# A change to a kernel

A Trainium2 kernel in raw Bass. Each change is traced through the code before it is run; then its result is given, and at the end why.

## The inputs

From the reference program:

~~~python
D_MODEL = 1024
BATCH = 1
SEQ = 512
DEPTH = 1
MEM_LEN = 256
FOX_HEADS = 8
FOX_HEAD_DIM = 64
DSA_HEADS = 8
DSA_HEAD_DIM = 64
IDX_HEADS = 8
IDX_DIM = 64
MEM_HEADS = 4
MEM_HEAD_DIM = 128
BRANCH_WIDTH = 512
N_BRANCHES = 3
D_FF = 2816
ROPE_THETA = 10000.0
Q_BLOCK = 128
TOPK_MAX = 256
EPS = 1e-6
SPLIT_SIZES = (
    BRANCH_WIDTH, BRANCH_WIDTH, BRANCH_WIDTH,
    FOX_HEADS,
    BRANCH_WIDTH, DSA_HEAD_DIM, DSA_HEAD_DIM,
    IDX_HEADS * IDX_DIM, IDX_DIM, IDX_HEADS,
    BRANCH_WIDTH,
    N_BRANCHES * D_MODEL,
)
SPLIT_POINTS = tuple(int(v) for v in np.cumsum(SPLIT_SIZES)[:-1])
D_IN = int(sum(SPLIT_SIZES))
HEAD_DIM = 64
N_HEADS_A = 8
N_KV_A = 2
N_HEADS_B = 8
N_KV_B = 2
WIDTH_A = N_HEADS_A * HEAD_DIM
WIDTH_B = N_HEADS_B * HEAD_DIM
MIX_WIDTH = WIDTH_A + WIDTH_B
WINDOW = 128
GRID_W = 64
D_FF_2 = ((8 * D_MODEL + 3 * 256 - 1) // (3 * 256)) * 256
IN_COLS = (N_HEADS_A + 2 * N_KV_A + N_HEADS_B + 2 * N_KV_B) * HEAD_DIM
def setup_inputs(seed=0):
    out = dict(first_inputs(seed))
    for name, value in second_inputs(seed + 1).items():
        if name != "x":
            out[name + "_2"] = value
    return out
def setup_inputs(seed=0):
    import zlib
    import numpy as np
    out = dict(_drawn_inputs(seed))
    spreads = {}
    factors = {'ffn1_norm': 3.6,
     'mix_norm': 3.261,
     'mem_norm': 8.0,
     'fox_q_norm': 8.0,
     'fox_k_norm': 8.0,
     'dsa_q_norm': 8.0,
     'dsa_k_norm': 8.0,
     'mem_q_norm': 8.0,
     'mem_k_norm': 8.0,
     'ffn2_norm': 5.041,
     'sink_b_2': 64.0,
     'norm_mix_pre_2': 7.77,
     'q_norm_a_2': 8.0,
     'k_norm_a_2': 8.0,
     'group_norm_a_2': 8.0,
     'group_norm_b_2': 8.0,
     'norm_mix_post_2': 8.0,
     'norm_ffn_pre_2': 8.0,
     'norm_ffn_post_2': 8.0}
    for name, (base, spread) in spreads.items():
        noise = np.random.default_rng([zlib.crc32(name.encode()), seed]).standard_normal(out[name].shape)
        drawn = base * np.exp(spread * noise) if base else spread * noise
        out[name] = __import__('jax').numpy.asarray(drawn.astype(out[name].dtype))
    for name, factor in factors.items():
        out[name] = (out[name] * factor).astype(out[name].dtype)
    return out
~~~

## The kernel

This version passes the check below. Parts that the changes do not touch are left out, as marked.

~~~python
from contextlib import ExitStack
import concourse.bass as bass
from concourse import mybir
ALU = mybir.AluOpType
ACT = mybir.ActivationFunctionType
AX = mybir.AxisListType
F32 = mybir.dt.float32
F32R = mybir.dt.float32r
I32 = mybir.dt.int32
P = 128
D = 1024
S = 512
MEM = 256
FF = 2816
HD = 64
KC = D // P
FT = FF // P
TT = S // P
MT = MEM // P
TOPK = 128
TOP_ROUNDS = TOPK // 8
# ... lines 22 to 26 left out
HEADS = 8
# ... lines 28 to 36 left out
C_ID, C_ONE, C_BLK, C_ROT, C_CAUSAL, C_UP, C_LOW, C_FREQ, C_SIGN = (
# ... lines 38 to 55 left out
SPL = 2
def two_blocks(nc, t, out):
    ctx = ExitStack()
    with ctx:
# ... lines 60 to 62 left out
        def at(name, shape, addr, dt=F32):
            return nc.alloc_sbuf_tensor_at(name, shape, dt, offset=addr)
        def size(shape):
# ... lines 66 to 88 left out
        sink = place("sink", [P, HEADS])
        sink_now = place("sink_now", [P, 8])
        best8 = place("best8", [P, TT, 8])
        work_at = top[0]
# ... lines 93 to 99 stand in the diff
        blk64 = const[:, C_BLK:C_BLK + P]
        rot = const[:, C_ROT:C_ROT + P]
        base = top[0]
        u_at = base
        u_hi = at("u_hi", [P, KC, S], u_at, F32R)
        u_lo = at("u_lo", [P, KC, S], u_at + 16384, F32R)
        o_at = u_at + 32768
        x_at = o_at + 24576
        s_at = x_at + 24576
# ... lines 109 to 115 left out
        oT = at("oT", [P, 12, S], o_at)
# ... lines 117 to 119 left out
        dq = at("dq", [P, 4, S], x_at + 8192)
        ik = at("ik", [P, S], x_at + 16384)
        dk = at("dk", [P, S], x_at + 18432)
        dvT = at("dvT", [P, S], x_at + 20480)
        c_sum = at("c_sum", [32 + HEADS, S], x_at + 22528, F32R)
        m_tok = at("m_tok", [P, MT, D], s_at)
# ... lines 126 to 132 stand in the diff
                      ("vh", [P, nk, ncol]), ("vl", [P, nk, ncol]),
# ... lines 134 to 152 stand in the diff
        o_lo = at("o_lo", [P, 12, S], x_at, F32R)
        mix_lo = at("mix_lo", [P, KC, S], u_at + 24576, F32R)
        mix_hi = at("mix_hi", [P, KC, S], u_at + 24576 + 16384, F32R)
        o2T = at("o2T", [P, KC, S], a_at)
# ... lines 157 to 173 left out
        c_dram = nc.dram_tensor("forget_sums", (2, HEADS, S), F32, kind="Internal").ap()
        bank = [ctx.enter_context(nc.psum_tensor(f"bank{i}", [P, S], F32)) for i in range(8)]
        raw_loaded = [sem(f"raw_loaded{i}") for i in range(RAW)]
        c_stored = sem("c_stored")
# ... lines 178 to 181 left out
        ld_const, ld_gain, ld_x, ld_pos, ld_mem, ld_tab, ld_sink, ld_c = (
# ... lines 183 to 188 left out
        n_sq, n_acc, n_std, n_rec, n_t, n_hi, n_lo = (
            sem("n_" + n) for n in ("sq", "acc", "std", "rec", "t", "hi", "lo"))
        f_silu, f_prod, f_hi, f_lo, f_out = (sem("f_" + n) for n in ("silu", "prod", "hi", "lo", "out"))
        h_sq, h_raw, h_sum, h_std, h_rec, h_out = (
            sem("h_" + n) for n in ("sq", "raw", "sum", "std", "rec", "out"))
        r_raw, r_rot, r_cos, r_sin, r_out = (sem("r_" + n) for n in ("raw", "rot", "cos", "sin", "out"))
        s_hi, s_lo = sem("s_hi"), sem("s_lo")
        v_raw, v_t = sem("v_raw"), sem("v_t")
        a_s, a_max, a_neg, a_shift, a_t, a_e, a_pl, a_pv, a_o, a_den, a_rec, a_out, a_sink = (
            sem("a_" + n) for n in ("s", "max", "neg", "shift", "t", "e", "pl", "pv", "o", "den", "rec", "out", "sink"))
        iw_t, iw_ready, fg, fg_a, c_ready, c_one = (
            sem(n) for n in ("iw_t", "iw_ready", "fg", "fg_a", "c_ready", "c_one"))
# ... lines 201 to 226 left out
            def panel(u, slot, w, a):
                unit(u, slot, raw_as(slot, KC), cols(w, a))
# ... lines 229 to 342 left out
        R_PREP, R_IQ, R_DQ, R_B2 = 0, 2, 6, 10
        RR_PREP, RR_MEM, RR_FOX, RR_B2 = 0, 2, 6, 10
        S_MEM, S_FOX, S_IDX, S_DSA, S_B2 = 0, 12, 24, 29, 35
        VR_PREP, VR_MEM, VR_FOX, VR_B2 = 0, 1, 5, 9
        VT_MEM, VT_FOX, VT_DSA, VT_B2 = 0, 4, 8, 9
        A_MEM, A_FOX, A_DSA, A_B2 = (0, 0, 0, 0, 0), (16, 8, 8, 4, 4), (48, 40, 40, 12, 8), (80, 72, 72, 20, 12)
        def done_before(base, per, i):
            return tuple(a + b * i for a, b in zip(base, per))
        def causal(qt):
# ... lines 352 to 356 left out
        def memory(qt):
            return 0, MT
        def q_blocks(keys, kb):
            q = [i for i in range(TT) if keys(i)[0] <= kb < keys(i)[1]]
            return q[0], q[-1] + 1
        def pair(st, keys, q=None, extra=None, extra_t=None, sinks=None):
            r = (slice(0, HD), slice(HD, P))
# ... lines 364 to 369 stand in the diff
            for h, job in enumerate(heads):
                nk = job["keys"](TT - 1)[1]
                for kb in range(nk):
                    steps.append((h, kb, kb, len(steps), n))
                    n += 1
                if job["sink"] is not None:
                    steps.append((h, nk, None, len(steps), n))
            return steps
        def last_step(steps, h):
# ... lines 379 to 389 stand in the diff
                return [(ident_r[:], masks_r[:, 0, :], 0, P)]
            return [(ident_r[:], topmask[:, qt, 0:hi * P], 0, hi * P)]
        def dsa_extra_t(e, kb, q0, q1):
            return [(topmask[:, qt, kb * P:(kb + 1) * P] if qt else masks_r[:, 0, :], ident_r[:],
                     (qt - q0) * P, (qt - q0 + 1) * P) for qt in range(q0, q1)]
        def band(q, e, qt, lo, hi):
# ... lines 396 to 401 left out
            return m + [(q[r, qt * P:(qt + 1) * P], bst["kl"][r, lo * P:hi * P], 0, (hi - lo) * P)]
        def band_t(e, kb, q0, q1):
            m = []
            if kb > q0:
                m.append((masks_r[:, 1, :], ident_r[:], 0, P))
# ... lines 407 to 417 stand in the diff
            b2_heads += pair(bst, window, q=q2[2 * k + 1], extra=lambda *a, k=k: band(q2[2 * k + 1][0], *a),
                             extra_t=band_t, sinks=2 * k)
        S_BANKS, T_BANKS, O_BANKS, DEN_BANK = (0, 1), (2, 3, 4), (6, 7), 5
# ... lines 421 to 423 left out
        def _(pe):
            def unit_mm(u, outs, rhs_hi, rhs_lo, n=S, per=None, before=None):
                slot = per[0] if per else 0
                pe.wait_ge(split_ready, u + 1)
                for c in range(KC):
                    if before:
                        before(c)
                    wh = w_hi[:, slot, c * P:(c + 1) * P]
                    wl = w_lo[:, slot, c * P:(c + 1) * P]
                    pe.matmul(outs[:, 0:n], wh, rhs_hi[:, c, :], start=(c == 0), stop=False)
                    pe.matmul(outs[:, 0:n], wh, rhs_lo[:, c, :], start=False, stop=False)
                    last = pe.matmul(outs[:, 0:n], wl, rhs_hi[:, c, :], start=False, stop=(c == KC - 1))
                last.then_inc(unit_done, 1)
            def panel(u, slot, b, rhs, before=None):
                unit_mm(u, bank[b], rhs[0], rhs[1], per=(slot,), before=before)
            def amid(c0, *steps):
                def before(c):
                    if c == c0:
                        for step in steps:
                            step()
                return before
            U = (u_hi, u_lo)
            def norm_sum(ni, n=S, groups=1):
                per = KC // groups
                for c in range(KC):
                    pe.wait_ge(n_sq, ni * KC + c + 1)
                    pe.matmul(bank[c // per][:, 0:n], ones, W[c % 2][:, 0:n], start=(c % per == 0),
                              stop=(c % per == per - 1)).then_inc(n_acc, 1)
            def norm_wait(ni):
                def before(c):
# ... lines 454 to 489 left out
            def head_sum(i, b, sq, m, n=S):
                pe.wait_ge(h_sq, i + 1)
                pe.matmul(bank[b][:, 0:n], m, sq[:, 0:n], start=True, stop=True).then_inc(h_sum, 1)
            def rotate(b, src):
                pe.matmul(bank[b][:], rot, src, start=True, stop=True).then_inc(r_rot, 1)
            def values(i_raw, b, src, n=TT):
                pe.wait_ge(v_raw, i_raw + 1)
                for kb in range(n):
                    last = pe.transpose(bank[b][:, kb * P:(kb + 1) * P], src[:, kb * P:(kb + 1) * P], ident)
                last.then_inc(v_t, 1)
            def attend(done, heads):
                s0, t0, b0, h0 = done[:4]
                steps = steps_of(heads)
                def scores(h, qt):
# ... lines 504 to 513 left out
                    for i, (lhs, rhs, c0, c1) in enumerate(sums):
                        last = pe.matmul(o[:, c0:c1], lhs, rhs, start=i == 0, stop=i == len(sums) - 1)
                    last.then_inc(a_s, 1)
                def scores_t(h, i, kb, t):
                    job = heads[h]
                    q0, q1 = q_blocks(job["keys"], kb) if kb is not None else (0, TT)
# ... lines 520 to 532 left out
                    if i == 0:
                        pe.wait_ge(a_shift, h0 + h + 1)
                    pe.matmul(o, ones_r[:], shift[:, h % 2, q0 * P:q1 * P], start=kb is None, stop=True).then_inc(a_t, 1)
                def values_mm(h, i, kb, b):
                    job = heads[h]
                    st, keys = job["st"], job["keys"]
                    nk = keys(TT - 1)[1]
                    q0, q1 = q_blocks(keys, kb)
                    c = slice(q0 * P, q1 * P)
                    o = bank[O_BANKS[h % 2]]
                    if kb == 0 and h >= 2:
                        pe.wait_ge(a_o, h0 + h - 1)
                    pe.wait_ge(a_pl, b0 + b + 1)
                    slot = b % nk
                    ph, pl = st["ph"][:, slot, c], st["pl"][:, slot, c]
                    vh, vl = st["vh"][:, kb, job["v"]], st["vl"][:, kb, job["v"]]
                    ragged_first, ragged_last = kb == 0 and q1 < TT, kb == nk - 1 and q0 > 0
                    if ragged_first:
                        pe.matmul(o[:], zero_r[:], st["kh"][:], start=True, stop=False)
                    pe.matmul(o[:, c], vh, ph, start=kb == 0 and not ragged_first, stop=False)
                    pe.matmul(o[:, c], vh, pl, start=False, stop=False)
                    last = pe.matmul(o[:, c], vl, ph, start=False, stop=kb == nk - 1 and not ragged_last)
# ... lines 555 to 560 stand in the diff
                for qt in range(TT):
                    scores(0, qt)
                for x, (h, i, kb, t, b) in enumerate(steps):
                    scores_t(h, i, kb, t)
                    if h + 1 < len(heads) and i < TT // 2:
# ... lines 566 to 575 left out
            for c in range(KC):
                for i in range(TT):
                    last = pe.transpose(bank[c][:, i * P:(i + 1) * P], x_tok[:, i, c * P:(c + 1) * P], ident)
                last.then_inc(xt_done, 1)
# ... lines 580 to 588 left out
            for k in range(4):
                pe.wait_ge(n_std, N_MIX + 1)
                panel(U_PREP + k, k % SPL, k, U, norm_wait(N_MIX) if k == 0 else None)
            head_sum(H_PREP, 4, W[0], blk64)
            pe.wait_ge(r_raw, RR_PREP + 2)
            rotate(6, W[2])
            for i in range(TT):
                last = pe.transpose(bank[5][:, i * HD:(i + 1) * HD], W[7][0:HD, i * P:(i + 1) * P], ident[0:HD, 0:HD])
            last.then_inc(iw_t, 1)
# ... lines 598 to 600 left out
            pe.wait_ge(r_out, R_PREP + 2)
            pe.wait_ge(iw_ready, 1)
            pe.wait_ge(v_raw, VR_PREP + 1)
            for c in range(KC):
                for i in range(MT):
                    last = pe.transpose(bank[c][:, i * P:(i + 1) * P], m_tok[:, i, c * P:(c + 1) * P], ident)
                last.then_inc(mt_done, 1)
# ... lines 608 to 648 stand in the diff
                        pe.wait_ge(g_sig, 4 * i + k - 3)
                    panel(U_GATE + 4 * i + k, k % SPL, 2 + k, U, hooks[k])
            def index_score(head, qt):
                i, e = head // 2, head % 2
                if e == 0 and qt == 1:
                    pe.wait_ge(s_lo, S_IDX + 2 + i)
# ... lines 655 to 661 left out
                pe.matmul(b, ist["ql"][r, i, q], ist["kh"][r, k], start=False, stop=True).then_inc(ix_s, 1)
            def index_head(head):
                def before(c):
# ... lines 665 to 667 left out
            pe.wait_ge(a_o, A_DSA[3])
            gates(0, True, [index_head(k) for k in range(4)])
            gates(1, False, [index_head(4 + k) for k in range(4)])
            with pe.Fori(2, 6) as i:
                gates(i, False, (None, amid(3, lambda: head_sum(H_DQ + i - 2, 6, W[4], blk64)), None, None))
                pe.wait_ge(h_out, H_DQ + i - 1)
                pe.wait_ge(r_out, R_DQ + i - 2)
                rotate(7, dq[:, bass.ds(i - 2, 1), :].rearrange("p a n -> p (a n)"))
# ... lines 676 to 687 stand in the diff
                    k = 6 * it + kk
                    n = BRANCH_ORDER[kk % 3]
                    slot = kk % SPL
                    if not first or kk >= 3:
# ... lines 692 to 695 left out
                    for half in range(2):
                        o = bank[2 * n + half][:]
                        for c in range(4):
# ... lines 699 to 702 left out
                            last = pe.matmul(o, w_lo[:, slot, a:a + P], o_hi[:, oc, :], start=False, stop=(c == 3))
                    last.then_inc(unit_done, 1)
# ... lines 705 to 722 left out
            def key_head(i, first):
                u = U_B2 + 8 * i
                h, r, rr, s, vr = H_B2 + 3 * i, R_B2 + 6 * i, RR_B2 + 3 * i, S_B2 + 8 * i, VR_B2 + 2 * i
                pe.wait_ge(a_o, A_B2[3] + 8 * i)
                panel(u, 0, 2, U, norm_wait(N_PRE) if first else None)
# ... lines 728 to 786 left out
        def _(act):
            def copy(out_, in_, s, **kw):
                act.activation(out_, in_, ACT.Copy, **kw).then_inc(s, 1)
# ... lines 790 to 824 left out
            def head_std(i, b, sq, width, n=S):
                act.wait_ge(h_sum, i + 1)
                act.activation(sq[:, 0:n], bank[b][:, 0:n], ACT.Sqrt, scale=1.0 / width, bias=EPS).then_inc(h_std, 1)
# ... lines 828 to 833 left out
            def attend(done, heads, put):
                s0, t0, b0, h0, g0 = done
                steps = steps_of(heads)
                def exps(h, i, kb, t, b):
                    job = heads[h]
                    o = bank[T_BANKS[t % 3]]
                    act.wait_ge(a_t, t0 + t + 1)
                    if kb is None:
                        r, k = job["rows"], job["sink"]
                        act.activation(sink_e[r], o[r, :], ACT.Exp, bias=sink_now[r, k:k + 1]).then_inc(a_e, 1)
                        return
                    nk = job["keys"](TT - 1)[1]
                    q0, q1 = q_blocks(job["keys"], kb)
                    c = slice(q0 * P, q1 * P)
                    if b >= nk:
                        act.wait_ge(a_pv, b0 + b - nk + 1)
                    act.activation(job["st"]["ph"][:, b % nk, c], o[:, 0:(q1 - q0) * P], ACT.Exp)
                    if b >= 3:
                        act.wait_ge(a_pl, b0 + b - 2)
                    act.activation(prob[b % 3][:, c], o[:, 0:(q1 - q0) * P], ACT.Exp).then_inc(a_e, 1)
                def output(h):
# ... lines 855 to 863 stand in the diff
                for x in range(len(steps) + PV_LAG + 1):
                    if x < len(steps):
                        exps(*steps[x])
                    if x - PV_LAG - 1 in ends:
                        output(ends[x - PV_LAG - 1])
            def value_high(vt, b, st):
                act.wait_ge(v_t, vt + 1)
                for e in range(2):
                    last = act.activation(st["vh"][:, :, 2 * e * HD:(2 * e + 1) * HD],
                                          bank[b][:].rearrange("p (k n) -> p k n", k=TT)[:, :, e * HD:(e + 1) * HD],
                                          ACT.Copy)
                last.then_inc(s_hi, 1)
# ... lines 876 to 885 left out
            for row, name in ((G_FQ, "fox_q_norm"), (G_FK, "fox_k_norm"), (G_DQ, "dsa_q_norm"), (G_DK, "dsa_k_norm"),
                              (G_QA, "q_norm_a_2"), (G_KA, "k_norm_a_2")):
                for h in range(2):
                    act.dma_start(gain_rows[row:row + 1, h * HD:(h + 1) * HD], t[name]).then_inc(ld_gain, 16)
# ... lines 890 to 893 left out
            act.dma_start(sink[:], t["sink_b_2"].to_broadcast([P, HEADS])).then_inc(ld_sink, 16)
# ... lines 895 to 917 left out
            act.activation(iw_tok[:], bank[5][:, 0:TT * HD].rearrange("p (i n) -> p i n", i=TT)[:, :, 32:32 + HEADS],
                           ACT.Copy, scale=float(HEADS ** -0.5 * HD ** -0.5)).then_inc(iw_ready, 1)
# ... lines 920 to 927 left out
            for part in range(2):
                act.dma_start(c_dram[part], c_sum[32 * part:32 * part + HEADS, :].bitcast(F32)).then_inc(c_stored, 16)
            squares(N_MEM, mT, lambda c: act.wait_ge(m_ready, c + 1), MEM)
# ... lines 931 to 940 stand in the diff
                value_copy(u + 2, 4, W[4], MEM)
# ... lines 942 to 979 stand in the diff
                copy(ist["qh"][:, i, :], iq[:, i, :], s_hi)
            def gate(i, k):
                act.wait_ge(unit_done, U_GATE + 4 * i + k + 1)
# ... lines 983 to 992 left out
            act.wait_ge(a_out, A_DSA[4])
            with act.Fori(2, 6) as i:
                act.wait_ge(h_out, H_DQ + i - 2)
                act.activation(W[4], dq[:, bass.ds(i - 2, 1), :].rearrange("p a n -> p (a n)"), ACT.Square).then_inc(h_sq, 1)
                gate(i, 0)
                head_std(H_DQ + i - 2, 6, W[4], HD)
                for k in range(1, 4):
                    gate(i, k)
            act.wait_ge(r_out, R_DQ + 4)
# ... lines 1002 to 1013 stand in the diff
            act.wait_ge(o_split, 3)
            with act.Fori(0, 4) as i:
                for k in range(2):
                    m = 2 * i + k
                    act.wait_ge(b_add, 4 * i + 3 + k)
                    act.activation(mix_hi[:, m, :], W[3 * k], ACT.Copy).then_inc(b_hi, 1)
# ... lines 1020 to 1029 left out
            def key_head(i, first):
# ... lines 1031 to 1033 left out
                act.wait_ge(a_out, A_B2[4] + 4 * i)
# ... lines 1035 to 1040 left out
                def high(k):
                    act.wait_ge(r_out, r + k + 1)
# ... lines 1043 to 1081 left out
        def _(dve):
# ... lines 1083 to 1089 left out
                def low(c):
                    dve.wait_ge(n_hi, SPLITS[ni] * KC + c + 1)
                    dve.tensor_tensor(lo[:, c, :], W[4 + c % 2][:, 0:n], hi[:, c, :].bitcast(F32),
                                      ALU.subtract).then_inc(n_lo, 1)
# ... lines 1094 to 1131 left out
            def rope(j, src, b, cos, sin, tmp, dst_):
                if src is dst_:
                    dve.wait_ge(r_rot, j + 1)
                dve.tensor_tensor(dst_, src, cos, ALU.mult).then_inc(r_cos, 1)
                if not isinstance(j, int) or j:
                    dve.wait_ge(r_out, j)
# ... lines 1138 to 1141 left out
                dve.tensor_tensor(dst_, dst_, tmp, ALU.add).then_inc(r_out, 1)
            def low(i, dst_, src, hi):
                dve.wait_ge(s_hi, i + 1)
                dve.tensor_tensor(dst_, src, hi.bitcast(F32), ALU.subtract).then_inc(s_lo, 1)
            def attend(done, heads, put, sink0=0):
                s0, t0, b0, h0, g0 = done
                steps = steps_of(heads)
                sunk = [h for h, job in enumerate(heads) if job["sink"] is not None]
                def maxes(h, qt):
                    lo, hi = heads[h]["keys"](qt)
# ... lines 1152 to 1155 left out
                def diagonal(h):
# ... lines 1157 to 1164 left out
                    for qt in range(TT):
                        last = dve.tensor_scalar(shift[:, h % 2, qt * P:(qt + 1) * P], ident, neg[:, h % 2, qt:qt + 1],
                                                 None, ALU.mult)
                    last.then_inc(a_shift, 1)
                def low_part(h, i, kb, t, b):
                    job = heads[h]
                    nk = job["keys"](TT - 1)[1]
                    q0, q1 = q_blocks(job["keys"], kb)
                    c = slice(q0 * P, q1 * P)
                    dve.wait_ge(a_e, t0 + t + 1)
# ... lines 1175 to 1181 stand in the diff
                        dve.wait_ge(a_e, t0 + max(x[3] for x in steps if x[0] == last) + 1)
                        dve.tensor_tensor(den, den, sink_e, ALU.add).then_inc(a_den, 1)
                        dve.wait_ge(a_den, k)
                    dve.reciprocal(inverse, den).then_inc(a_rec, 1)
                    dve.wait_ge(a_rec, g0 + g + 1)
                    o = put(slice(0, P), g)
                    dve.tensor_tensor(o, o, inverse, ALU.mult).then_inc(a_out, 1)
# ... lines 1189 to 1196 stand in the diff
                        maxes(h + 1, 2 * i)
                        maxes(h + 1, 2 * i + 1)
                    if h + 1 < len(heads) and i == TT // 2:
                        diagonal(h + 1)
                    if 1 <= x <= len(steps) and steps[x - 1][2] is not None:
                        low_part(*steps[x - 1])
                    if x - PV_LAG - 2 in ends:
                        output(ends[x - PV_LAG - 2])
            def value_low(i, st, b):
                dve.wait_ge(s_hi, i + 1)
                for e in range(2):
                    c = slice(2 * e * HD, (2 * e + 1) * HD)
                    last = dve.tensor_tensor(st["vl"][:, :, c],
                                             bank[b][:].rearrange("p (k n) -> p k n", k=TT)[:, :, e * HD:(e + 1) * HD],
                                             st["vh"][:, :, c].bitcast(F32), ALU.subtract)
                last.then_inc(s_lo, 1)
            def value_ones(st):
                dve.memset(st["vh"][:, :, HD:2 * HD].bitcast(F32), 1.0)
                dve.memset(st["vl"][:, :, HD:2 * HD].bitcast(F32), 0.0)
# ... lines 1216 to 1243 left out
            last.then_inc(gain_ready, 1)
# ... lines 1245 to 1278 left out
            dve.wait_ge(r_raw, RR_PREP + 1)
# ... lines 1280 to 1290 left out
            dve.tensor_tensor_scan(e, W[6][0:HEADS], z, 0.0, ALU.mult, ALU.add).then_inc(fg, 1)
            dve.wait_ge(fg, 5)
            dve.tensor_copy(c_sum[0:HEADS, :], e).then_inc(c_ready, 1)
# ... lines 1294 to 1324 stand in the diff
            def index_pair(i, first):
                for k in range(6):
                    e, qt = k // 3, 1 + k % 3
# ... lines 1328 to 1345 left out
            def top_round(r):
                for qt in range(1, TT):
                    dve.max(best8[:, qt, :], score[:, qt, 0:(qt + 1) * P]).then_inc(tk_max, 1)
                for qt in range(1, TT):
                    sc = score[:, qt, 0:(qt + 1) * P]
                    dve.reg_mov(found, (TT - 1) * r + qt)
                    dve.wait_ge(ix_acc, 24)
                    dve.wait_ge(tk_max, found)
                    dve.match_replace(sc, best8[:, qt, :], sc, TAKEN).then_inc(tk_rep, 1)
                dve.reg_mov(found, (TT - 1) * r + 2 * (TT - 1))
                dve.wait_ge(ix_acc, 24)
# ... lines 1357 to 1378 stand in the diff
                dve.tensor_tensor(o_lo[:, c, :], oT[:, c, :], o_hi[:, c, :].bitcast(F32), ALU.subtract).then_inc(o_split, 1)
            def mixed(mp, first):
                if not first:
# ... lines 1382 to 1409 left out
            def key_head(i):
# ... lines 1411 to 1414 left out
                def low_of(k):
                    hi, lo = ((ast["kh"], ast["kl"]), (bst["kh"], bst["kl"]), *q2)[k]
                    dve.wait_ge(s_hi, s + k + 1)
                    if k in (3, 5):
                        dve.scalar_tensor_tensor(out=lo[:], in0=rtmp[:, k, :], scalar=float(HD ** -0.5),
                                                 in1=hi[:].bitcast(F32), op0=ALU.mult, op1=ALU.subtract).then_inc(s_lo, 1)
# ... lines 1421 to 1512 left out
~~~

## The check

Each version is built for the chip and then run in the instruction-level simulator with its race detector on. The run must end, and the outputs must be finite and agree with the reference within bounds. A version can fail by a data race, a semaphore race, a deadlock, NaN or inf, wrong values, a read of memory that it has not written, or a refusal by the build. The simulator fills memory that was never written with NaN and refuses most reads of bytes that still belong to an earlier tile. The race detector takes semaphore waits and drains, with what follows from them, as order. Queue order serves between TensorE's matmuls and transposes, except in the row-tile case below; on another engine it does not order a compute instruction's write after an earlier compute instruction's read, whatever the distance. It also counts as data races, when nothing orders them, two engines on one PSUM bank and 32-partition quadrant, reads included; two matmuls from different row tiles of one tiling mode into one bank and quadrant; and two Pool instructions in which different Q7 cores both read or both write the same 16 partitions, the cores being counted from each operand's start partition. A wait on an engine's compute instruction covers its earlier compute instructions. Most reads of SBUF or PSUM bytes last written under another tensor's name are refused, padding included.

## Change 1, to the kernel above

~~~diff
--- before.py
+++ after.py
@@ -93,7 +93,6 @@
         work = place("work", [P, 10, S])
         W = [work[:, i, :] for i in range(10)]
         shift = at("shift", [P, 2, S], work_at + 5 * 2048, F32R)
-        q_second = (at("q_second_h", [P, S], work_at + 2048, F32R), at("q_second_l", [P, S], work_at + 2 * 2048, F32R))
         den, sink_e, inverse, prob = W[3], W[2], W[4], W[7:10]
         ident = const[:, C_ID:C_ID + P]
         ones = const[:, C_ONE:C_ONE + P]
@@ -126,7 +125,7 @@
         mT = at("mT", [P, KC, MEM], s_at + 8192)
         m_hi = at("m_hi", [P, KC, MEM], s_at + 16384, F32R)
         m_lo = at("m_lo", [P, KC, MEM], s_at + 24576, F32R)
-        def staging(tag, a, nk, ncol, queries=True):
+        def staging(tag, a, nk, ncol, queries=True, share={}):
             kw = nk * P
             names = (("qh", [P, S]), ("ql", [P, S])) if queries else ()
             names += (("kh", [P, kw]), ("kl", [P, kw]),
@@ -134,19 +133,30 @@
                       ("ph", [P, nk, S]), ("pl", [P, nk, S]))
             d = {}
             for n, shape in names:
+                if n in share:
+                    d[n] = share[n]
+                    continue
                 d[n] = at(tag + n, shape, a, F32R)
                 a += size(shape)
             return d, a
         mst, e_at = staging("m_", s_at + 32768, MT, P)
         assert e_at <= s_at + 49152
+        probs = {n: mst[n] for n in ("ph", "pl")}
+        mst2, m_end = staging("m2_", s_at, MT, P, share=probs)
+        assert m_end <= s_at + 8192
         fst, e_at = staging("f_", s_at, TT, 3 * HD)
-        c_q = at("c_q", [4, 2, S], e_at, F32R)
-        c_k = at("c_k", [4, 2, S], e_at + 4096, F32R)
-        assert e_at + 8192 <= s_at + 49152
+        probs = {n: fst[n] for n in ("ph", "pl")}
+        fst2, e_at = staging("f2_", e_at, TT, 3 * HD, share=probs)
+        assert e_at <= s_at + 49152
+        c_q = at("c_q", [36, 2, S], o_at + 8192, F32R)
+        c_k = at("c_k", [36, 2, S], o_at + 8192 + 4096, F32R)
         sig = at("sig", [P, 24, S], s_at)
         i_at = s_at + 14 * 2048
         ist = {n: at("i_" + n, [P, S], i_at + 2048 * k, F32R) for k, n in enumerate(("kh", "kl"))}
         ist["qh"], ist["ql"] = (at("i_q" + n, [P, 4, S], i_at + 4096 + 8192 * k, F32R) for k, n in enumerate("hl"))
+        q_later = [(at(f"d_qh{k}", [P, S], a, F32R), at(f"d_ql{k}", [P, S], b, F32R))
+                   for k, a, b in ((1, work_at + 2048, work_at + 2 * 2048), (2, x_at + 16384, x_at + 20480),
+                                   (3, x_at + 22528, work_at))]
         dst, e_at = staging("d_", u_at, TT, 3 * HD)
         assert e_at <= o_at
         o_hi = at("o_hi", [P, 12, S], u_at, F32R)
@@ -364,6 +374,8 @@
             return [{"st": st, "keys": keys, "q": q or (st["qh"], st["ql"]), "rows": r[e], "den": r[1 - e],
                      "v": slice(e * HD, e * HD + P), "e": e, "extra": extra, "extra_t": extra_t,
                      "sink": sinks + e if sinks is not None else None} for e in range(2)]
+        def group(heads):
+            return 1 if heads[0]["den"] is None else 2
         def steps_of(heads):
             steps = []
             n = 0
@@ -379,11 +391,11 @@
             return max(x[3] for x in steps if x[0] == h and x[2] is not None)
         def last_block(steps, h):
             return max(x[4] for x in steps if x[0] == h and x[2] is not None) + 1
-        def fox_extra(e, qt, lo, hi):
+        def fox_extra(k, e, qt, lo, hi):
             return [(ident_r[:], masks_r[:, 0, :], qt * P, (qt + 1) * P),
-                    (c_q[:, e, qt * P:(qt + 1) * P], c_k[:, e, lo * P:hi * P], 0, (hi - lo) * P)]
-        def fox_extra_t(e, kb, q0, q1):
-            return [(c_k[:, e, kb * P:(kb + 1) * P], c_q[:, e, q0 * P:q1 * P], 0, (q1 - q0) * P),
+                    (c_q[32 * k:32 * k + 4, e, qt * P:(qt + 1) * P], c_k[32 * k:32 * k + 4, e, lo * P:hi * P], 0, (hi - lo) * P)]
+        def fox_extra_t(k, e, kb, q0, q1):
+            return [(c_k[32 * k:32 * k + 4, e, kb * P:(kb + 1) * P], c_q[32 * k:32 * k + 4, e, q0 * P:q1 * P], 0, (q1 - q0) * P),
                     (masks_r[:, 0, :], ident_r[:], 0, P)]
         def dsa_extra(e, qt, lo, hi):
             if qt == 0:
@@ -407,11 +419,15 @@
             if kb < q1 - 1:
                 m.append((masks_r[:, 2, :], ident_r[:], (kb + 1 - q0) * P, (kb + 2 - q0) * P))
             return m
-        mem_heads = [{"st": mst, "keys": memory, "q": (mst["qh"], mst["ql"]), "rows": slice(0, P), "den": None,
-                      "v": slice(0, P), "e": 0, "extra": None, "extra_t": None, "sink": None}]
-        fox_heads = pair(fst, causal, extra=fox_extra, extra_t=fox_extra_t)
-        dsa_heads = (pair(dst, causal, extra=dsa_extra, extra_t=dsa_extra_t)
-                     + pair(dst, causal, q=q_second, extra=dsa_extra, extra_t=dsa_extra_t))
+        mem_heads = [{"st": st, "keys": memory, "q": (st["qh"], st["ql"]), "rows": slice(0, P), "den": None,
+                      "v": slice(0, P), "e": 0, "extra": None, "extra_t": None, "sink": None} for st in (mst, mst2)]
+        fox_heads = []
+        for k, st in enumerate((fst, fst2)):
+            fox_heads += pair(st, causal, extra=lambda *a, k=k: fox_extra(k, *a),
+                              extra_t=lambda *a, k=k: fox_extra_t(k, *a))
+        dsa_heads = []
+        for k in range(4):
+            dsa_heads += pair(dst, causal, q=q_later[k - 1] if k else None, extra=dsa_extra, extra_t=dsa_extra_t)
         b2_heads = []
         for k in range(2):
             b2_heads += pair(ast, whole, q=q2[2 * k])
@@ -555,6 +571,8 @@
                     if ragged_last:
                         last = pe.matmul(o[:], zero_r[:], st["kh"][:], start=False, stop=True)
                     if job["den"] is None:
+                        if kb == 0 and h:
+                            pe.wait_ge(a_o, h0 + h)
                         pe.matmul(bank[DEN_BANK][:], ones_r[:], ph, start=kb == 0, stop=False)
                         last = pe.matmul(bank[DEN_BANK][:], ones_r[:], pl, start=False, stop=kb == nk - 1)
                     last.then_inc(a_pv, 1)
@@ -608,41 +626,73 @@
             pe.wait_ge(m_ready, KC)
             norm_sum(N_MEM, MEM)
             pe.wait_ge(n_std, N_MEM + 1)
-            def mem_head(i, first):
+            def mem_head(i, second, first):
                 u, h = U_MEM + 4 * i, H_MEM + 2 * i
-                if not first:
-                    pe.wait_ge(a_o, i)
                 panel(u, 0, 2, U)
+                def sum_q():
+                    if second:
+                        pe.wait_ge(h_std, h - 1)
+                    head_sum(h, 6, W[0], ones)
                 def km_hook(c):
                     if first:
                         norm_wait(N_MEM)(c)
                     if c == 5:
-                        head_sum(h, 6, W[0], ones)
+                        sum_q()
                 unit_mm(u + 1, bank[3], m_hi, m_lo, n=MEM, per=(1,), before=km_hook)
-                unit_mm(u + 2, bank[4], m_hi, m_lo, n=MEM, per=(0,),
-                        before=amid(6, lambda: head_sum(h + 1, 7, W[2], ones, MEM)))
-                panel(u + 3, 1, 5, U, amid(3, lambda: values(VR_MEM + i, 1, W[4], MT)))
-                pe.wait_ge(r_raw, RR_MEM + i + 1)
-                pe.wait_ge(s_lo, S_MEM + 3 * i + 3)
-                attend(done_before(A_MEM, (4, 2, 2, 1, 1), i), mem_heads)
-            mem_head(0, True)
-            with pe.Fori(1, 4) as i:
-                mem_head(i, False)
-            def fox_pair(i, first):
+                def sum_k():
+                    if second:
+                        pe.wait_ge(h_std, h)
+                    head_sum(h + 1, 7, W[2], ones, MEM)
+                unit_mm(u + 2, bank[4], m_hi, m_lo, n=MEM, per=(0,), before=amid(6, sum_k))
+                if second:
+                    pe.wait_ge(r_raw, RR_MEM + i)
+                def v():
+                    if second:
+                        pe.wait_ge(s_lo, S_MEM + 3 * i)
+                    values(VR_MEM + i, 1, W[4], MT)
+                panel(u + 3, 1, 5, U, amid(3, v))
+            def mem_pair(i, first):
+                if not first:
+                    pe.wait_ge(a_o, 2 * i)
+                mem_head(2 * i, False, first)
+                mem_head(2 * i + 1, True, False)
+                pe.wait_ge(r_raw, RR_MEM + 2 * i + 2)
+                pe.wait_ge(s_lo, S_MEM + 6 * i + 6)
+                attend(done_before(A_MEM, (8, 4, 4, 2, 2), i), mem_heads)
+            mem_pair(0, True)
+            with pe.Fori(1, 2) as i:
+                mem_pair(i, False)
+            def fox_pair(i, second):
                 u, h = U_FOX + 4 * i, H_FOX + 2 * i
-                pe.wait_ge(a_o, A_FOX[3] + 2 * i)
+                if second:
+                    pe.wait_ge(r_out, R_IQ + i)
                 rotate(0, iq[:, bass.ds(i, 1), :].rearrange("p a n -> p (a n)"))
                 panel(u, 0, 2, U)
-                panel(u + 1, 1, 3, U, amid(3, lambda: head_sum(h, 6, W[0], blk64)))
-                panel(u + 2, 0, 4, U, amid(3, lambda: head_sum(h + 1, 7, W[2], blk64)))
-                panel(u + 3, 1, 5, U, amid(3, lambda: values(VR_FOX + i, 1, W[6])))
-                pe.wait_ge(s_lo, S_FOX + 3 * i + 3)
-                pe.wait_ge(ld_c, 32 * (i + 1))
-                pe.wait_ge(r_out, R_IQ + i + 1)
-                attend(done_before(A_FOX, (8, 8, 8, 2, 1), i), fox_heads)
-            fox_pair(0, True)
-            with pe.Fori(1, 4) as i:
-                fox_pair(i, False)
+                def sum_q():
+                    if second:
+                        pe.wait_ge(h_std, h - 1)
+                    head_sum(h, 6, W[0], blk64)
+                panel(u + 1, 1, 3, U, amid(3, sum_q))
+                def sum_k():
+                    if second:
+                        pe.wait_ge(h_std, h)
+                    head_sum(h + 1, 7, W[2], blk64)
+                panel(u + 2, 0, 4, U, amid(3, sum_k))
+                if second:
+                    pe.wait_ge(r_raw, RR_FOX + i)
+                def v():
+                    if second:
+                        pe.wait_ge(s_lo, S_FOX + 3 * i)
+                    values(VR_FOX + i, 1, W[6])
+                panel(u + 3, 1, 5, U, amid(3, v))
+            with pe.Fori(0, 2) as i:
+                pe.wait_ge(a_o, A_FOX[3] + 4 * i)
+                fox_pair(2 * i, False)
+                fox_pair(2 * i + 1, True)
+                pe.wait_ge(s_lo, S_FOX + 6 * i + 6)
+                pe.wait_ge(ld_c, 64 * (i + 1))
+                pe.wait_ge(r_out, R_IQ + 2 * i + 2)
+                attend(done_before(A_FOX, (16, 16, 16, 4, 2), i), fox_heads)
             def gates(i, first, hooks=(None,) * 4):
                 for k in range(4):
                     if not first:
@@ -676,12 +726,9 @@
             pe.wait_ge(ix_relu, 24)
             pe.wait_ge(g_sig, 24)
             values(VR_PREP, 1, dvT)
-            pe.wait_ge(s_lo, S_DSA + 2)
             pe.wait_ge(tk_mask, 3)
-            with pe.Fori(0, 2) as i:
-                pe.wait_ge(a_o, A_DSA[3] + 4 * i)
-                pe.wait_ge(s_lo, S_DSA + 4 + 2 * i)
-                attend(done_before(A_DSA, (16, 16, 16, 4, 2), i), dsa_heads)
+            pe.wait_ge(s_lo, S_DSA + 6)
+            attend(A_DSA, dsa_heads)
             pe.wait_ge(a_o, A_B2[3])
             def branches(it, first):
                 for kk in range(6):
@@ -855,9 +902,10 @@
                     job = heads[h]
                     r, o = job["rows"], bank[O_BANKS[h % 2]]
                     act.wait_ge(a_pv, b0 + last_block(steps, h))
-                    if h % 2 == 0 and not (isinstance(g0, int) and g0 + h == 0):
-                        act.wait_ge(a_rec, g0 + h // 2)
-                    act.activation(put(r, h // 2), o[r, :], ACT.Copy)
+                    size = group(heads)
+                    if h % size == 0 and not (isinstance(g0, int) and g0 + h == 0):
+                        act.wait_ge(a_rec, g0 + h // size)
+                    act.activation(put(r, h // size), o[r, :], ACT.Copy)
                     act.activation(den[r], bank[DEN_BANK][:] if job["den"] is None else o[job["den"], :],
                                    ACT.Copy).then_inc(a_o, 1)
                 ends = {last_step(steps, h): h for h in range(len(heads))}
@@ -931,10 +979,12 @@
             norm_std(N_MEM, MEM)
             norm_hi(N_MEM, m_hi, MEM)
             act.wait_ge(n_lo, (N_MEM + 1) * KC)
-            def mem_head(i, first):
+            def mem_head(i, st, second, first):
                 u, h = U_MEM + 4 * i, H_MEM + 2 * i
+                if second:
+                    act.wait_ge(s_lo, S_MEM + 3 * i - 1)
                 head_square(h, u, 2, W[0], W[1])
-                if not first:
+                if not first and not second:
                     act.wait_ge(a_out, i)
                 head_square(h + 1, u + 1, 3, W[2], W[3], MEM)
                 head_std(h, 6, W[0], P)
@@ -942,38 +992,45 @@
                 head_std(h + 1, 7, W[2], P, MEM)
                 raw_copy(u + 3, 5, iq[:, bass.ds(i, 1), :].rearrange("p a n -> p (a n)"))
                 act.wait_ge(h_out, h + 1)
-                copy(mst["qh"][:], W[1], s_hi)
+                copy(st["qh"][:], W[1], s_hi)
                 act.wait_ge(h_out, h + 2)
-                copy(mst["kh"][:], W[3][:, 0:MEM], s_hi)
+                copy(st["kh"][:], W[3][:, 0:MEM], s_hi)
                 act.wait_ge(v_t, VT_MEM + i + 1)
-                copy(mst["vh"][:], bank[1][:, 0:MEM].rearrange("p (k n) -> p k n", k=MT), s_hi)
-                attend(done_before(A_MEM, (4, 2, 2, 1, 1), i), mem_heads, lambda r, g: oT[r, 8 + i, :])
-            mem_head(0, True)
-            with act.Fori(1, 4) as i:
-                mem_head(i, False)
-            def fox_pair(i, first):
+                copy(st["vh"][:], bank[1][:, 0:MEM].rearrange("p (k n) -> p k n", k=MT), s_hi)
+            def mem_pair(i, first):
+                mem_head(2 * i, mst, False, first)
+                mem_head(2 * i + 1, mst2, True, False)
+                attend(done_before(A_MEM, (8, 4, 4, 2, 2), i), mem_heads, lambda r, g: oT[r, 8 + 2 * i + g, :])
+            mem_pair(0, True)
+            with act.Fori(1, 2) as i:
+                mem_pair(i, False)
+            def fox_pair(i, st, second):
                 u, h = U_FOX + 4 * i, H_FOX + 2 * i
-                if first:
-                    act.wait_ge(c_one, 2)
-                    act.wait_ge(c_stored, 32)
-                for dst_, r in ((c_q, 0), (c_k, 2)):
-                    act.dma_start(dst_[r:r + 2, :, :].bitcast(F32), c_dram[:, bass.ds(2 * i, 2), :]).then_inc(ld_c, 16)
+                if second:
+                    act.wait_ge(s_lo, S_FOX + 3 * i - 1)
                 head_square(h, u, 2, W[0], W[1])
-                act.wait_ge(a_out, A_FOX[4] + i)
+                if not second:
+                    act.wait_ge(a_out, A_FOX[4] + i)
                 head_square(h + 1, u + 1, 3, W[2], W[3])
                 head_std(h, 6, W[0], HD)
                 value_copy(u + 2, 4, W[6])
                 head_std(h + 1, 7, W[2], HD)
                 act.wait_ge(h_out, h + 1)
-                copy(fst["qh"][:], W[1], s_hi)
+                copy(st["qh"][:], W[1], s_hi)
                 act.wait_ge(h_out, h + 2)
-                copy(fst["kh"][:], W[3], s_hi)
-                value_high(VT_FOX + i, 1, fst)
+                copy(st["kh"][:], W[3], s_hi)
+                value_high(VT_FOX + i, 1, st)
                 raw_copy(u + 3, 5, dq[:, bass.ds(i, 1), :].rearrange("p a n -> p (a n)"))
-                attend(done_before(A_FOX, (8, 8, 8, 2, 1), i), fox_heads, lambda r, g: oT[r, i, :])
-            fox_pair(0, True)
-            with act.Fori(1, 4) as i:
-                fox_pair(i, False)
+            act.wait_ge(c_one, 2)
+            act.wait_ge(c_stored, 32)
+            with act.Fori(0, 2) as i:
+                for k in range(2):
+                    for dst_, r in ((c_q, 32 * k), (c_k, 32 * k + 2)):
+                        act.dma_start(dst_[r:r + 2, :, :].bitcast(F32),
+                                      c_dram[:, bass.ds(4 * i + 2 * k, 2), :]).then_inc(ld_c, 16)
+                fox_pair(2 * i, fst, False)
+                fox_pair(2 * i + 1, fst2, True)
+                attend(done_before(A_FOX, (16, 16, 16, 4, 2), i), fox_heads, lambda r, g: oT[r, 2 * i + g, :])
             act.wait_ge(a_o, A_DSA[3])
             copy(ist["kh"][:], ik[:], s_hi)
             for i in range(4):
@@ -1002,12 +1059,9 @@
             act.wait_ge(ix_acc, 24)
             copy(dst["kh"][:], dk[:], s_hi)
             value_high(VT_DSA, 1, dst)
-            with act.Fori(0, 2) as i:
-                act.wait_ge(a_t, A_DSA[1] + 16 * i)
-                copy(dst["qh"][:], dq[:, bass.ds(2 * i, 1), :], s_hi)
-                copy(q_second[0][:], dq[:, bass.ds(2 * i + 1, 1), :], s_hi)
-                attend(done_before(A_DSA, (16, 16, 16, 4, 2), i), dsa_heads,
-                       lambda r, g: oT[r, bass.ds(2 * i + 4 + g, 1), :])
+            for k in range(4):
+                copy((q_later[k - 1] if k else (dst["qh"],))[0][:], dq[:, k, :], s_hi)
+            attend(A_DSA, dsa_heads, lambda r, g: oT[r, 4 + g, :])
             for n in BRANCH_ORDER:
                 act.wait_ge(a_out, A_B2[4] if n == 1 else A_DSA[4])
                 copy(o_hi[:, 4 * n:4 * n + 4, :], oT[:, 4 * n:4 * n + 4, :], o_split_hi)
@@ -1175,7 +1229,7 @@
                     dve.tensor_tensor(job["st"]["pl"][:, b % nk, c], prob[b % 3][:, c],
                                       job["st"]["ph"][:, b % nk, c].bitcast(F32), ALU.subtract).then_inc(a_pl, 1)
                 def output(g):
-                    last = min(2 * g + 1, len(heads) - 1)
+                    last = (g + 1) * group(heads) - 1
                     dve.wait_ge(a_o, h0 + last + 1)
                     if last in sunk:
                         k = sink0 + sunk.index(last) // 2 + 1
@@ -1189,8 +1243,8 @@
                 for qt in range(TT):
                     maxes(0, qt)
                 diagonal(0)
-                groups = (len(heads) + 1) // 2
-                ends = {last_step(steps, min(2 * g + 1, len(heads) - 1)): g for g in range(groups)}
+                size = group(heads)
+                ends = {last_step(steps, (g + 1) * size - 1): g for g in range(len(heads) // size)}
                 for x in range(len(steps) + PV_LAG + 3):
                     h, i = steps[x][:2] if x < len(steps) else (len(heads), 0)
                     if h + 1 < len(heads) and i < TT // 2:
@@ -1294,31 +1348,34 @@
             dve.wait_ge(c_ready, 1)
             dve.tensor_tensor(c_sum[32:32 + HEADS, :], e, c_sum[0:HEADS, :].bitcast(F32), ALU.subtract).then_inc(c_ready, 1)
             norm_split(N_MEM, N_MEM, mT, G_MEM, m_hi, m_lo, MEM)
-            def mem_head(i):
+            def mem_head(i, st):
                 h, s = H_MEM + 2 * i, S_MEM + 3 * i
                 head_norm(h, W[0], W[1], G_MQ)
                 head_norm(h + 1, W[2], W[3], G_MK, MEM)
-                low(s, mst["ql"][:], W[1], mst["qh"][:])
-                low(s + 1, mst["kl"][:], W[3][:, 0:MEM], mst["kh"][:])
-                low(s + 2, mst["vl"][:], bank[1][:, 0:MEM].rearrange("p (k n) -> p k n", k=MT), mst["vh"][:])
-                attend(done_before(A_MEM, (4, 2, 2, 1, 1), i), mem_heads, lambda r, g: oT[r, 8 + i, :])
-            with dve.Fori(0, 4) as i:
-                mem_head(i)
+                low(s, st["ql"][:], W[1], st["qh"][:])
+                low(s + 1, st["kl"][:], W[3][:, 0:MEM], st["kh"][:])
+                low(s + 2, st["vl"][:], bank[1][:, 0:MEM].rearrange("p (k n) -> p k n", k=MT), st["vh"][:])
+            with dve.Fori(0, 2) as i:
+                mem_head(2 * i, mst)
+                mem_head(2 * i + 1, mst2)
+                attend(done_before(A_MEM, (8, 4, 4, 2, 2), i), mem_heads, lambda r, g: oT[r, 8 + 2 * i + g, :])
             value_ones(fst)
+            value_ones(fst2)
             dve.memset(c_q[:].bitcast(F32), -1.0).then_inc(c_one, 1)
             dve.memset(c_k[:].bitcast(F32), 1.0).then_inc(c_one, 1)
-            def fox_pair(i):
+            def fox_pair(i, st):
                 h, s = H_FOX + 2 * i, S_FOX + 3 * i
                 q = iq[:, bass.ds(i, 1), :].rearrange("p a n -> p (a n)")
                 rope(R_IQ + i, q, 0, cos1[:], sin1[:], W[7], q)
                 head_norm(h, W[0], W[1], G_FQ)
                 head_norm(h + 1, W[2], W[3], G_FK)
-                low(s, fst["ql"][:], W[1], fst["qh"][:])
-                low(s + 1, fst["kl"][:], W[3], fst["kh"][:])
-                value_low(s + 2, fst, 1)
-                attend(done_before(A_FOX, (8, 8, 8, 2, 1), i), fox_heads, lambda r, g: oT[r, i, :])
-            with dve.Fori(0, 4) as i:
-                fox_pair(i)
+                low(s, st["ql"][:], W[1], st["qh"][:])
+                low(s + 1, st["kl"][:], W[3], st["kh"][:])
+                value_low(s + 2, st, 1)
+            with dve.Fori(0, 2) as i:
+                fox_pair(2 * i, fst)
+                fox_pair(2 * i + 1, fst2)
+                attend(done_before(A_FOX, (16, 16, 16, 4, 2), i), fox_heads, lambda r, g: oT[r, 2 * i + g, :])
             low(S_IDX, ist["kl"][:], ik[:], ist["kh"][:])
             for i in range(4):
                 low(S_IDX + 1 + i, ist["ql"][:, i, :], iq[:, i, :], ist["qh"][:, i, :])
@@ -1357,22 +1414,21 @@
                 dve.wait_ge(tk_rep, found)
             with dve.Fori(0, 4) as i:
                 q = dq[:, bass.ds(i, 1), :].rearrange("p a n -> p (a n)")
+                for r in range(TOP_ROUNDS // 4):
+                    top_round(TOP_ROUNDS // 4 * i + r)
                 head_norm(H_DQ + i, W[4], q, G_DQ)
                 dve.wait_ge(h_out, H_DQ + i + 1)
                 rope(R_DQ + i, q, 7, cos1[:], sin1[:], W[5], q)
-                for r in range(TOP_ROUNDS // 4):
-                    top_round(TOP_ROUNDS // 4 * i + r)
             for qt in range(1, TT):
                 dve.tensor_scalar(topmask[:, qt, 0:(qt + 1) * P], score[:, qt, 0:(qt + 1) * P], TAKEN / 2, NEG,
                                   ALU.is_gt, ALU.mult).then_inc(tk_mask, 1)
             low(S_DSA, dst["kl"][:], dk[:], dst["kh"][:])
             value_ones(dst)
             value_low(S_DSA + 1, dst, 1)
-            with dve.Fori(0, 2) as i:
-                low(S_DSA + 2 + 2 * i, dst["ql"][:], dq[:, bass.ds(2 * i, 1), :], dst["qh"][:])
-                low(S_DSA + 3 + 2 * i, q_second[1][:], dq[:, bass.ds(2 * i + 1, 1), :], q_second[0][:])
-                attend(done_before(A_DSA, (16, 16, 16, 4, 2), i), dsa_heads,
-                       lambda r, g: oT[r, bass.ds(2 * i + 4 + g, 1), :])
+            for k in range(4):
+                hi, lo = q_later[k - 1] if k else (dst["qh"], dst["ql"])
+                low(S_DSA + 2 + k, lo[:], dq[:, k, :], hi[:])
+            attend(A_DSA, dsa_heads, lambda r, g: oT[r, 4 + g, :])
             for place, n in enumerate(BRANCH_ORDER):
                 c = slice(4 * n, 4 * n + 4)
                 dve.wait_ge(o_split_hi, place + 1)
~~~

### Trace

1. Hunks in order.
 - `q_second` is removed. `staging` gains `share`. New `mst2` at `s_at`, and new `fst2` after `fst`, borrow `ph`/`pl`.
 - `c_q`/`c_k` grow to 36 rows and move to `o_at + 8192`. `q_later` adds three query pairs for DSA.
 - `group(heads)` is added. The fox extras take rows `32*k..32*k+4`. `mem_heads` becomes two heads, `fox_heads` four, `dsa_heads` eight.
 - `values_mm` gains a wait on `a_o` before `DEN_BANK`.
 - PE: `mem_pair`, `fox_pair` with `second`, and a single DSA `attend`.
 - ACT: `output` grouping, and the same pairs. The forget-sum DMAs become four per trip on `ld_c`.
 - DVE: grouping in `output` and `ends`, the same pairs, top rounds before `head_norm`, and DSA lows for four pairs.

2. Space of the staging. `mst2` has qh 2048, ql 2048, kh 1024, kl 1024, vh 1024, vl 1024 = 8192 bytes, so `assert m_end <= s_at + 8192` holds exactly. `fst` is 4*2048 + 2*3072 + 2*8192 = 30720. `fst2` adds 8192 + 6144 = 14336, total 45056 <= 49152. Both asserts hold. `mst2` lies on `m_tok`, which is last read by the transposes that precede `pe.wait_ge(m_ready, KC)` and the memory norm.

3. `c_q` and `c_k`, 4096 bytes each, cover oT chunks 4 to 7. Memory heads write chunks 8 to 11 and fox writes 0 to 3. The memset fills all 36 rows before `act.wait_ge(c_one, 2)`. For k = 1 the DMAs fill rows 32, 33 of `c_q` and 34, 35 of `c_k`, leaving -1 in `c_q[34:36]` and 1 in `c_k[32:34]`. The product is c_q - c_k as for k = 0. Head slices are `4*i + 2*k`: 0, 2, 4, 6. Four DMAs give 64 per trip, matching `64 * (i + 1)`. Partition 32 is a legal row-tile start by the Trainium skill's TensorE page.

4. Does the second memory head overwrite banks or W slices still being read? Take i = 1, h = H_MEM + 2.
 - Bank 6: `wait_ge(h_std, h - 1)` is the count after the first head's query std.
 - Bank 7: `wait_ge(h_std, h)` covers its key std.
 - Bank 5: `wait_ge(r_raw, RR_MEM + 1)` covers the first `raw_copy`.
 - Bank 1: `wait_ge(s_lo, S_MEM + 3)` covers the first head's third low, which itself follows the ACT copy through `s_hi`.
 - Banks 2, 3 and 4: PE waited on the first head's `v_raw` inside `values`. ACT's `value_copy` comes after both `head_square` calls.
 - W[0..3] on ACT: `wait_ge(s_lo, S_MEM + 2)` covers the lows that read W[1] and W[3].
 - W[4]: ACT waited on `v_t` of the first head.
 These close.

5. Counts for the memory pair. Each head adds 4 to `a_s`, 2 to `a_t`, 2 to `a_pl`, 1 to `a_o` and 1 to `a_out`, since `group` returns 1. Two heads give (8, 4, 4, 2, 2), and two trips give (16, 8, 8, 4, 4) = `A_FOX`. The tuple is right, provided every increment happens.

6. The `a_o` wait on `DEN_BANK`: head 1, kb = 0 waits for `h0 + 1`. In the first pair ACT's `output(0)` waits only for head 0's two values. It also follows the `exps` of its own iteration, whose `scores_t` comes before the delayed values on PE. The value of PV_LAG is left out. No cycle arises here for a lag of 1 or 2, because steps stop at index 3.

7. Does DVE produce everything the second memory head needs? `steps_of(mem_heads)` with `memory(qt)` = (0, MT) gives nk = 2, with no sink. Steps (h, i) are (0,0), (0,1), (1,0), (1,1). The index i is kb, so it never exceeds 1.
 DVE's loop:
 - Before it: `maxes(0, qt)` for four qt, then `diagonal(0)`.
 - x = 0, (0,0): `i < TT // 2` is 0 < 2, so `maxes(1, 0)` and `maxes(1, 1)`.
 - x = 1, (0,1): `maxes(1, 2)`, `maxes(1, 3)`, then `low_part` of step 0.
 - x = 2, (1,0): `h + 1 < len(heads)` is 2 < 2, false. `low_part` of step 1 follows.
 - x = 3, (1,1): false again.
 - x >= 4: h = 2, false.
 `if h + 1 < len(heads) and i == TT // 2: diagonal(h + 1)` needs i = 2 with h = 0. No such step exists, so `diagonal(1)` is never emitted.

8. Who waits on it? `diagonal` ends with `last.then_inc(a_shift, 1)`, the only printed increment of `a_shift`. PE, in `scores_t` of head 1 at i = 0, issues `pe.wait_ge(a_shift, h0 + h + 1)` = 0 + 1 + 1 = 2. Only `diagonal(0)` has run, so the value is 1.
 Could a later call raise it? DVE at x = 3 runs `low_part(*steps[2])`, which waits `a_e >= 3`. ACT's `exps` for step 2 waits `a_t >= 3`. PE would raise `a_t` to 3 only by the matmul after the `a_shift` wait. If DVE reaches `output(0)` first, it still enters that `low_part` before any later `attend`. PE waits on DVE, DVE on ACT, ACT on PE. The cycle has no exit on any schedule.

9. Was this hidden before? The old `mem_heads` held one head, so `h + 1 < len(heads)` was never true for memory. The fox and DSA lists have `keys(TT - 1)[1]` = 4 for causal attention, and the band list has 4 too, so i reaches 2 there and `diagonal` runs. Only the newly doubled memory list has two key blocks.

10. Remaining places. The fox second-pair waits mirror step 4: `h_std`, `r_raw` and `s_lo` at `S_FOX + 3*i`. `value_ones(fst2)` lands at s_at + 38912 to 45056, over part of `mst`. DVE's last memory `output` waits on `a_o`, which follows the last `a_pv`, so PE has finished reading there. For DSA, `q_later[2]` low uses W[0], `q_later[0]` uses W[1] and W[2], and `attend` uses W[3] to W[9]; `sink_e` is W[2], but DSA has no sink. The moved top rounds keep round order and precede `head_norm`. None of these is reached before the memory stall.

11. Weighing: no earlier race was found in the printed lines of the first memory pair's preparation, and the operands look legal to build. The first fault met is the missing `diagonal(1)`, certain on every schedule, in the first `attend` of the kernel. The forecast is that PE stays at `a_shift >= 2`, with ACT and DVE behind it, and the run never ends.

Verdict before the run: it deadlocks (chance of passing: 2 in 100).

### Result

The version deadlocked.

~~~text
DeadlockException: Deadlock detected!
simulate(): machine quiescent with 42 timeline(s) still parked — deadlock:
  core 0 I-1028: parked on SemWait { wait: SyncWait { sync_type: semaphore, id: 108, ant_name: Some("unit_done"), wait_mode: sem_ge_reg, wait_value: None, wait_reg: Some("Pool_used_value") }, receive_overhead_ns: 35 }
  core 0 I-11062: parked on SemWait { wait: SyncWait { sync_type: semaphore, id: 107, ant_name: Some("split_ready"), wait_mode: sem_ge_reg, wait_value: None, wait_reg: Some("SP_wait_value") }, receive_overhead_ns: 0 }
  core 0 I-1989: parked on SemWait { wait: SyncWait { sync_type: semaphore, id: 157, ant_name: Some("a_shift"), wait_mode: sem_ge_imm, wait_value: Some(2), wait_reg: None }, receive_overhead_ns: 29 }
~~~

## Trying a fix

Steps 7 and 8 found this fault. I-1989, parked on `a_shift` with wait value 2, is PE's wait for head 1 of the first memory pair. Parked `unit_done` and `split_ready` waits are likely downstream. `diagonal(1)` must follow the last `maxes(1, 3)`, at block 1.

~~~diff
--- before.py
+++ after.py
@@ -1237,4 +1237,6 @@
                         dve.tensor_tensor(den, den, sink_e, ALU.add).then_inc(a_den, 1)
                         dve.wait_ge(a_den, k)
+                    if g:
+                        dve.wait_ge(a_out, g0 + g)
                     dve.reciprocal(inverse, den).then_inc(a_rec, 1)
                     dve.wait_ge(a_rec, g0 + g + 1)
@@ -1251,5 +1253,5 @@
                         maxes(h + 1, 2 * i)
                         maxes(h + 1, 2 * i + 1)
-                    if h + 1 < len(heads) and i == TT // 2:
+                    if h + 1 < len(heads) and i == min(TT // 2, heads[h]["keys"](TT - 1)[1] - 1):
                         diagonal(h + 1)
                     if 1 <= x <= len(steps) and steps[x - 1][2] is not None:
@@ -1402,4 +1404,5 @@
             found = dve.alloc_register("found")
             def top_round(r):
+                dve.wait_ge(ix_acc, 24)
                 for qt in range(1, TT):
                     dve.max(best8[:, qt, :], score[:, qt, 0:(qt + 1) * P]).then_inc(tk_max, 1)
~~~

With two blocks the `min` gives 1, with four still 2, so `a_shift` reaches 2. One likely hidden race is closed too: `reciprocal` overwriting `inverse` while the earlier group's product reads it, now held by `a_out`; the moved first `dve.max` also gets a wait for `ix_acc` to reach 24. Neither wait needs a later DVE instruction. The remaining risk is the never-reached fox and DSA code and the left-out lines. Chance of passing: 72 in 100.

The patched version passed the check.

The pass confirms that `diagonal(1)` now comes and that the patch cures the stall; nothing ran on a chip. "must follow the last `maxes(1, 3)`, at block 1" is too narrow: the two following steps, before `low_part`, would serve too. `diagonal(1)` now precedes `low_part` of step 0. The `a_out` and `ix_acc` waits only add order. They rested on the left-out `PV_LAG` and index lines, and no run shows either was needed.

## Why change 1 failed

The deciding rule comes from the code: a wait needs an emitted increment. Before the change the one-head memory list never needed a second diagonal, so a test that two key blocks cannot reach did no harm. The Trainium skill's page on debugging hangs lists unsatisfiable semaphore waits as a cause of hangs, so a chip would hang too (not run).

The trace in hindsight. The forecast before the run was right. Steps 7 and 8 decided it, and both hold. Step 6 rested on the left-out `PV_LAG` and PE loop lines, and step 4 partly on the left-out body of `head_square`. Step 9's four blocks for causal attention, and its claim that only memory has two, rested on the left-out key functions. The failing run settled the `a_shift` count; the patched version's pass shows no fault in the fox and DSA places of steps 3 and 10 under the check, with the added `a_out` wait and the added `ix_acc` wait before the moved top rounds. Step 11's remark on races covers the preparation, not the outputs of the two memory heads, where the patched version adds a wait whose need was not tested.

To carry over. When a list handed to a software-pipelined loop grows from one item to several, check that each item but the last has enough steps to reach the fixed index at which the next item's work is issued, and count the increments against the consumer's wait.
